# A change to a kernel

A Trainium2 kernel in Tile. Each change is traced through the code before it is run; then its result is given, and at the end why.

## The inputs

From the reference program:

~~~python
D_MODEL = 1024
BATCH = 1
SEQ = 256
DEPTH = 4
N_MIXERS = 3
HEAD_DIM = 64
RMS_EPS = 1e-6
SWA_Q_HEADS = D_MODEL // HEAD_DIM
SWA_KV_HEADS = SWA_Q_HEADS // 4
SWA_WINDOW = 128
ROPE_THETA = 150000.0
GLA_HEADS = 4
GLA_DK = D_MODEL // 2
GLA_DV = D_MODEL
GLA_RANK = 16
GLA_TAU = 16.0
GLA_CHUNK = 64
FOX_HEADS = D_MODEL // HEAD_DIM
FOX_BLOCK = 128
D_FF = -(-8 * D_MODEL // (3 * 256)) * 256
DEPTH_2 = 1
MIX_WIDTH = D_MODEL
WIDTH_A = MIX_WIDTH // 2
WIDTH_B = MIX_WIDTH - WIDTH_A
N_HEADS_A = WIDTH_A // HEAD_DIM
DIFF_V_DIM = 2 * HEAD_DIM
N_HEADS_B = WIDTH_B // DIFF_V_DIM
DILATED_PATTERNS = ((128, 1), (512, 4), (2048, 16))
D_FF_2 = 2816
CONV_WIDTH = 3
NUM_BUCKETS = 32
MAX_DISTANCE = 2048
N_BIAS_HEADS = N_HEADS_A + N_HEADS_B
Q_BLOCK = 128
EPS = 1e-6
NEG = -1e30
PROJ_WIDTH = 3 * WIDTH_A + 2 * N_HEADS_B * 2 * HEAD_DIM + WIDTH_B
_drawn_inputs = setup_inputs
def setup_inputs(seed=0):
    out = dict(first_inputs(seed))
    for name, value in second_inputs(seed + 1).items():
        if name != "x":
            out[name + "_2"] = value
    return out
def setup_inputs(seed=0):
    import zlib
    import numpy as np
    out = dict(_drawn_inputs(seed))
    spreads = {}
    factors = {'swa_sinks': 8.0,
     'gla_b_gate': 5.493,
     'gla_head_norm': 4.97,
     'q_norm_a_2': 8.0,
     'k_norm_a_2': 8.0,
     'q_norm_b_2': 6.807,
     'k_norm_b_2': 6.977,
     'lambda_q1_2': 3.159,
     'lambda_k1_2': 2.955,
     'lambda_q2_2': 16.102,
     'lambda_k2_2': 13.156,
     'conv_b_2': 5.098}
    for name, (base, spread) in spreads.items():
        noise = np.random.default_rng([zlib.crc32(name.encode()), seed]).standard_normal(out[name].shape)
        drawn = base * np.exp(spread * noise) if base else spread * noise
        out[name] = __import__('jax').numpy.asarray(drawn.astype(out[name].dtype))
    for name, factor in factors.items():
        out[name] = (out[name] * factor).astype(out[name].dtype)
    return out
~~~

## The kernel

This version passes the check below. Parts that the changes do not touch are left out, as marked.

~~~python
import math
from collections import deque
from contextlib import ExitStack
import numpy as np
import concourse.bass as bass
import concourse.tile as tile
from concourse import mybir
from concourse.bass import ds, ts
from concourse.masks import make_identity
from concourse._compat import with_exitstack
F32 = mybir.dt.float32
F32R = mybir.dt.float32r
# ... lines 13 to 15 left out
AF = mybir.ActivationFunctionType
ALU = mybir.AluOpType
AX = mybir.AxisListType
PSUM = bass.MemoryType.PSUM
# ... lines 20 to 25 stand in the diff
NF = FF // P
EPS = 1e-6
NEG = -1e30
LAMBDA_INIT = 0.8 - 0.6 * math.exp(-0.3 * 0)
NO_SYNC = mybir.DependencyInfo(mybir.DependencyClass.NoSync, mybir.DependencyReason.DATA)
EXP_FUNCS = (AF.Exp, AF.Ln)
SILU_FUNCS = (AF.Silu,)
PK, PN = 4, 256
CW = 2 * PK * PN
HEADS_IN_FLIGHT = 6
class Chunk:
    def __init__(self, src, a, b):
        self.src, self.a, self.b = src, a, b
        self.raw = None
        self.pieces = [Piece(self, k, min(a, k + PK)) for k in range(0, a, PK)]
class Piece:
    def __init__(self, chunk, k0, k1):
        self.chunk, self.k0, self.k1 = chunk, k0, k1
        self.users, self.hi, self.lo = 0, None, None
    def __call__(self, k, c=slice(None)):
        return self.hi[:, k - self.k0, c], self.lo[:, k - self.k0, c]
class AdaChunk:
    def __init__(self, src):
        self.src, self.users, self.raw = src, 0, None
class Head:
    def __init__(self, gen, ready=lambda: True, pre=None):
        self.gen, self.ready, self.pre = gen, ready, pre
@with_exitstack
def kernel_body(ctx: ExitStack, tc: tile.TileContext, I: dict, out: bass.AP, stop: int = 99):
    nc = tc.nc
    PE, ACT, DVE, POOL = nc.tensor, nc.scalar, nc.vector, nc.gpsimd
    N_RAW, N_PIECE, N_ADA = 3, 4, 3
    const = ctx.enter_context(tc.tile_pool(name="const", bufs=1))
    wraw = ctx.enter_context(tc.tile_pool(name="wraw", bufs=N_RAW))
    whi = ctx.enter_context(tc.tile_pool(name="whi", bufs=N_PIECE))
    wlo = ctx.enter_context(tc.tile_pool(name="wlo", bufs=N_PIECE))
    araw = ctx.enter_context(tc.tile_pool(name="araw", bufs=N_ADA))
    slab = ctx.enter_context(tc.tile_pool(name="slab", bufs=6))
    tmp = ctx.enter_context(tc.tile_pool(name="tmp", bufs=2))
# ... lines 65 to 67 left out
    uid = [0]
    def nm(s):
        uid[0] += 1
        return f"{s}_{uid[0]}"
# ... lines 72 to 78 stand in the diff
        return tm(list(shape), dtype, "k1")
    def sl_tile(shape, dtype, name):
        return slab.tile(shape, dtype, tag="slab", name=nm(name))
    table = [None]
    def act(out_, in_, func, **kw):
        cls = "exp" if func in EXP_FUNCS else "silu" if func in SILU_FUNCS else None
        if cls is not None and table[0] != cls:
            ACT.preload_act_table_set("natural_log_exp_and_others" if cls == "exp" else "silu_and_others")
            table[0] = cls
        return ACT.activation(out_, in_, func, **kw)
    units = []
    sides = []
    lane, lane_on = deque(), []
    def unit(fn, pieces=(), pump=True):
        for p in pieces:
            p.users += 1
        units.append((fn, list(pieces), pump))
    def spawn(gen):
        try:
            next(gen)
            sides.append(gen)
        except StopIteration:
            pass
    def advance(gens):
        for g in list(gens):
            try:
                next(g)
            except StopIteration:
                gens.remove(g)
# ... lines 108 to 121 left out
    def flush_sides():
        while sides:
            advance(sides)
# ... lines 125 to 131 left out
    def pump(splitting=True, weights=10 ** 6):
        moved = True
        while moved:
            moved = False
            raw_live[:] = [c for c in raw_live if any(q.hi is None for q in c.pieces)]
            if loads and len(raw_live) < N_RAW and n_loaded[0] < weights:
                n_loaded[0] += 1
                c = loads.popleft()
                c.raw = wraw.tile([P, c.a, c.b], F32, tag="raw", name=nm("raw"))
# ... lines 141 to 144 left out
            if ada_loads and len(ada_live) < N_ADA:
                c = ada_loads.popleft()
                c.raw = araw.tile([P, CW], F32, tag="ar", name=nm("ar"))
# ... lines 148 to 151 left out
            if splitting and splits and splits[0].chunk.raw is not None and len(piece_live) < N_PIECE:
                q = splits.popleft()
                n = q.k1 - q.k0
                q.hi = whi.tile([P, n, q.chunk.b], F32R, tag="hi", name=nm("hi"))
                q.lo = wlo.tile([P, n, q.chunk.b], F32R, tag="lo", name=nm("lo"))
# ... lines 157 to 163 left out
        for _, pieces, _ in units:
# ... lines 165 to 175 left out
        for fn, pieces, pmp in units:
# ... lines 177 to 187 left out
    ones = const.tile([P, P], F32, tag="ones", name="ones")
# ... lines 189 to 230 left out
    def pcol(name, k=0):
        c0 = col[name] + k
        return pT[:, c0:c0 + 1]
    def pcols(name, n, k=0):
        c0 = col[name] + k
        return pT[:, c0:c0 + n]
# ... lines 237 to 252 left out
    def turn_rows(t, pr):
        pt = ps("T")
        PE.transpose(pt[:, 0:P], pr, ident)
        DVE.tensor_copy(pT[:, t * P:(t + 1) * P], pt[:, 0:P])
    def mm3(o, st, mv, start, stop_):
        (sh, sl), (mh, ml) = st, mv
        PE.matmul(o, sh, mh, start=start, stop=False)
        PE.matmul(o, sh, ml, start=False, stop=False)
        PE.matmul(o, sl, mh, start=False, stop=stop_)
    def split(src, hi, lo):
        ACT.copy(hi, src)
# ... lines 264 to 270 stand in the diff
        yield
        yield
        pt = ps("T")
        for cb in range(4):
            PE.transpose(pt[:, cb * P:(cb + 1) * P], m[:, cb * P:(cb + 1) * P], ident)
        DVE.tensor_tensor(
            mods[l][:, b * 16:(b + 1) * 16].rearrange("p (g c) -> p g c", g=4),
# ... lines 278 to 281 left out
    def ada(n, pump=True):
        for _ in range(n):
            if not ada_queue:
                return
            l, b, kt = ada_queue.popleft()
            w, cname = ada_src[l]
            ch = AdaChunk(w[kt * P:(kt + 1) * P, b * CW:(b + 1) * CW])
            def emit(l=l, b=b, kt=kt, ch=ch, cname=cname):
                if b == 0 and kt == 0:
# ... lines 291 to 298 stand in the diff
                if kt == KT - 1:
# ... lines 300 to 324 stand in the diff
        DVE.tensor_tensor(r, y, y, op=ALU.mult)
        DVE.scalar_tensor_tensor(m, r, -0.5, m, op0=ALU.mult, op1=ALU.mult)
        DVE.scalar_tensor_tensor(r, m, 1.5, y, op0=ALU.add, op1=ALU.mult)
        return r
    def rstd_wide(ps_sum, n):
        w = ps_sum.shape[-1]
        m, yi, t = k1([P, w]), k1([P, w], I32), k1([P, w])
        DVE.tensor_scalar(m, ps_sum, 1.0 / n, EPS, op0=ALU.mult, op1=ALU.add)
        DVE.tensor_scalar(yi, m.bitcast(I32), 1, None, op0=ALU.arith_shift_right)
        DVE.tensor_scalar(yi, yi, -1.0, float(0x5F3759DF), op0=ALU.mult, op1=ALU.add)
        y = yi.bitcast(F32)
        for _ in range(3):
            DVE.scalar_tensor_tensor(t, y, -0.5, m, op0=ALU.mult, op1=ALU.mult)
# ... lines 338 to 403 stand in the diff
    def group_tm(c, evac):
        accs = {}
        for k, pc in enumerate(c.pieces):
            for tb in range(2):
                def emit(k=k, tb=tb, pc=pc):
                    if k == 0:
                        accs[tb] = ps("acc")
                    a = accs[tb][:, 0:c.b]
                    for kk in range(pc.k0, pc.k1):
                        mm3(a, h(kk, slice(tb * P, (tb + 1) * P)), pc(kk), kk == 0, kk == KT - 1)
# ... lines 414 to 427 stand in the diff
            if k == PK:
                drain()
            return mv(k)
# ... lines 431 to 438 stand in the diff
            accs = {}
            for n, ch in enumerate(src):
                for pc in ch.pieces:
                    for i in range(2):
                        def emit(n=n, pc=pc, i=i, c=c, accs=accs):
                            if n == 0 and pc.k0 == 0:
                                accs[i] = ps("acc")
                            a = accs[i][:, 0:S]
                            for kk in range(pc.k0, pc.k1):
                                g = 8 * n + kk
                                mm3(a, pc(kk, slice(i * P, (i + 1) * P)), av(g), g == 0, g == NF - 1)
                            if g == NF - 1:
                                ev(a, 2 * c + i)
                        unit(emit, [pc], pump=not (c == 3 and pc.k1 == NF % 8 and n == 2))
    def ffn_acts():
        st = {}
        def av(f):
            return st["t"][f // 4][:, 0, f % 4, :], st["t"][f // 4][:, 1, f % 4, :]
        def alloc():
            st["t"] = [sl_tile([P, 2, 4, S], F32R, "act") for _ in range(6)]
        return alloc, av
    def act_out(f, sg, u, av):
        a = tm([P, S], F32, "qr")
# ... lines 462 to 487 stand in the diff
        PE.matmul(s[:, 0:P], identb, causal, start=False, stop=True)
        PE.matmul(s[:, P:3 * P], qa(1), ka(2), start=True, stop=False)
        if mask_prev:
            PE.matmul(s[:, P:3 * P], identb, band, start=False, stop=True)
        else:
            PE.matmul(s[:, 2 * P:3 * P], identb, causal, start=False, stop=True)
        sl = (slice(0, P), slice(P, 3 * P))
# ... lines 495 to 524 left out
        pt = tm([P, 512], F32, "pt")
# ... lines 526 to 541 left out
        o["hi"] = sl_tile([P, KT, S], F32R, "ohi")
        o["lo"] = sl_tile([P, KT, S], F32R, "olo")
    cossin = const.tile([P, 2, S], F32, tag="cossin", name="cossin")
    sinks = const.tile([P, 32], F32, tag="sinks", name="sinks")
    def rope(a, scale, dst):
        rt = k1()
        for r in range(4):
            src = 32 * (r ^ 1)
            act(rt[32 * r:32 * r + 32, :], a[src:src + 32, :], AF.Copy, scale=scale if r % 2 else -scale)
        t1 = k1()
        DVE.scalar_tensor_tensor(t1, a, scale, cossin[:, 0, :], op0=ALU.mult, op1=ALU.mult)
# ... lines 553 to 559 stand in the diff
                st["kk"] = sl_tile([P, 4, S], F32, "kk")
                st["v"] = sl_tile([P, 2, PN], F32, "v")
                o_alloc(o)
            kr = k1()
            yield from rope(a, 1.0, kr)
            yield
            for e in range(2):
                for d in range(2):
                    (DVE.tensor_copy if d else ACT.copy)(
                        st["kk"][64 * d:64 * d + 64, 2 * t + e, :], kr[64 * e:64 * e + 64, :])
            yield
            yield
            done.add(("k", t))
# ... lines 573 to 579 left out
        def heads(g):
            for i in range(2):
                res = {}
                for e in range(2):
                    hd = 4 * g + 2 * i + e
                    sl = slice(64 * e, 64 * e + 64)
                    lane.append(Head(causal_head(
                        res, e,
                        lambda b, sl=sl, i=i: st["q", g][sl, i, b * P:(b + 1) * P],
                        lambda n, sl=sl: st["kk"][sl, g, 0:n * P],
                        True, sinks[:, li * 16 + hd:li * 16 + hd + 1],
                        lambda e, b: st["v"][:, b, g * 64:(g + 1) * 64],
                        lambda i=i: (o["hi"][:, 2 * g + i, :], o["lo"][:, 2 * g + i, :])),
                        lambda i=i: {("q", g, i), ("k", g // 2), "v"} <= done))
        def ev_q(i, a, g):
# ... lines 595 to 607 stand in the diff
        ada(2)
# ... lines 609 to 616 stand in the diff
        m = k1()
        DVE.tensor_scalar(m[0:n], a, bias, 0.0, op0=ALU.add, op1=ALU.min)
        act(ab[0:n], ab[0:n], AF.Exp, scale=-1.0)
        act(ab[0:n], ab[0:n], AF.Ln, bias=ones[0:n, 0:1])
        yield
# ... lines 622 to 640 stand in the diff
            o_alloc(o)
            lf = k1([16, S])
            lc = [tm([16, S], F32, "sq") for _ in range(2)]
            def chain():
                yield from log_sigmoid(lf, narrow_rows(), pT[0:16, col["bf"]:col["bf"] + 1], 16)
                yield
                DVE.tensor_tensor_scan(lc[0], ones[0:16, 0:1].to_broadcast([16, S]), lf, 0.0,
                                       op0=ALU.mult, op1=ALU.add)
                DVE.tensor_scalar_mul(lc[1], lc[0], -1.0)
                st["lc"] = lc
            spawn(chain())
        def qk_alloc(c):
            t = sl_tile([66, 2, 4, S], F32, "qk")
# ... lines 654 to 660 left out
        def ev_qk(e, i, a, c):
            if e == 0 and i == 0:
                qk_alloc(c)
                if c:
                    qk_rows(c)
            t = st["qk", c][e]
            for y in range(2):
                sl = slice(64 * y, 64 * y + 64)
                if e == 0:
                    ACT.activation(t[0:64, 2 * i + y, :], a[sl], AF.Copy, scale=0.125)
                else:
                    DVE.tensor_copy(t[0:64, 2 * i + y, :], a[sl])
            if e == 1 and i == 1:
                heads(c)
        def heads(c):
            for i in range(2):
                res = {}
                for e in range(2):
                    hl = 2 * i + e
                    lane.append(Head(causal_head(
                        res, e,
                        lambda b, hl=hl: st["qk", c][0][:, hl, b * P:(b + 1) * P],
                        lambda n, hl=hl: st["qk", c][1][:, hl, 0:n * P],
                        False, None,
                        lambda e, b, i=i: st["v"][:, b, (4 * c + 2 * i + e) * 64:(4 * c + 2 * i + e + 1) * 64],
                        lambda i=i: (o["hi"][:, 2 * c + i, :], o["lo"][:, 2 * c + i, :])),
                        lambda: {("v", c), ("rows", c)} <= done))
        def ev_v(tb, a, c):
# ... lines 689 to 708 stand in the diff
            st["q"], st["k"] = qk[:, 0], qk[:, 1]
            lb = sl_tile([P, 2, 4, S], F32, "lb")
            st["E"], st["b"] = lb[:, 0], lb[:, 1]
            qke = sl_tile([P, 2, 4, S], F32, "qke")
            st["qe"], st["ke"] = qke[:, 0], qke[:, 1]
            st["at"] = sl_tile([P, 4, 3, P], F32, "at")
            st["v"] = sl_tile([P, 2, D], F32, "v")
            st["sr"] = sl_tile([P, KT, S], F32, "sr")
            for hd in range(4):
                for bl in (0, 2):
# ... lines 719 to 725 stand in the diff
            def chain(hd):
                a = ps("S")
                PE.matmul(a[:, 0:S], wg[:, hd * P:(hd + 1) * P], al, start=True, stop=True)
                yield from log_sigmoid(ls[:, hd, :], a[:, 0:S], pcol("bgate", hd), P)
                for y in range(2):
                    sl = slice(y * P, (y + 1) * P)
                    DVE.tensor_tensor_scan(b[:, hd, sl], ones, ls[:, hd, sl], 0.0, op0=ALU.mult, op1=ALU.add)
# ... lines 733 to 738 left out
        def level_products(li):
            qe, ke = (st["q"], st["k"]) if li == 7 else (st["qe"], st["ke"])
            for hp in range(2):
                a = ps("S")
                for y in range(2):
                    hd = 2 * hp + y
                    for bl in range(2):
                        c0 = (2 * y + bl) * P
# ... lines 747 to 764 left out
            a = ps("S")
# ... lines 766 to 783 left out
        def ev_qk(e, i, a, c):
            if e == 0 and i == 0 and c == 0:
                alloc()
            if e == 0:
                ACT.activation(st["q"][:, 2 * c + i, :], a, AF.Copy, scale=float(np.float32(P ** -0.5)))
            else:
                DVE.tensor_copy(st["k"][:, 2 * c + i, :], a)
            if (e, i, c) == (1, 1, 1):
                st["qk"] = True
        def finish_head(hd):
# ... lines 794 to 801 left out
            sq = tm([P, 2, S], F32, "pt")
            ACT.activation(sq, os_, AF.Square)
            yield
            s2 = ps("S")
# ... lines 806 to 809 left out
            for e in range(2):
                t = tm([P, S], F32, "nt")
                DVE.scalar_tensor_tensor(t, os_[:, e, :], pcol("hnorm", e), r, op0=ALU.mult, op1=ALU.mult)
                t2 = k1()
                DVE.tensor_tensor(t2, t, st["sr"][:, 2 * hd + e, :], op=ALU.mult)
                split(t2, o["hi"][:, 2 * hd + e, :], o["lo"][:, 2 * hd + e, :])
        def start_heads():
            drain()
            act(st["sr"], st["sr"], AF.Silu)
# ... lines 819 to 826 stand in the diff
            group_tm(cols(w_in, D + c * PN),
                     lambda tb, a, c=c: ACT.copy(st["v"][:, tb, c * PN:(c + 1) * PN], a))
            ada(1)
        for c in range(4):
            group([cols(w_in, 2 * D + c * PN)],
# ... lines 832 to 839 stand in the diff
        yield
        vec = tm([12, 512], F32, "pt")
        DVE.tensor_tensor(vec, a[0:12, :], m_lg, op=ALU.add)
        nc.gpsimd.dma_start(bias_d, vec)
    def toeplitz(res, key, hd):
# ... lines 845 to 855 left out
        DVE.reduce_sum(ld, lp, axis=AX.X)
# ... lines 857 to 863 left out
        s = ps("S")
# ... lines 865 to 870 left out
        DVE.reduce_max(mx, p, axis=AX.X)
# ... lines 872 to 881 left out
    def transpose_full(p):
        t = ps("T")
        for kb in range(2):
            for n, qb in enumerate((1, 0)):
                PE.transpose(t[:, kb * S + qb * P:kb * S + (qb + 1) * P], p[:, n, kb * P:(kb + 1) * P], ident)
# ... lines 887 to 893 stand in the diff
            st["v"] = [v[:, 0], v[:, 1]]
            o_alloc(o)
            for name in ("q_norm_a_2", "q_norm_b_2"):
                g8[name] = tm([P, 1], F32, "g8" + name, 1)
                DVE.tensor_scalar_mul(g8[name], pcol(name), 0.125)
        def head_norm(a, gcol, dst, key):
            qs = tm([P, S], F32, "qs")
            ACT.copy(qs, a)
            sq = k1()
# ... lines 903 to 910 left out
        def ev_qk(e, i, a, part, c):
            if (part, c, e, i) == (0, 0, 0, 0):
                alloc()
            if e == 0 and i == 0:
                st["qk", part, c] = sl_tile([P, 2, 2, S], F32, "qk")
            sx = "ab"[part]
            gcol = pcol(f"k_norm_{sx}_2") if e else g8[f"q_norm_{sx}_2"]
            spawn(head_norm(a, gcol, st["qk", part, c][:, e, i, :], (part, c, e, i)))
        def ev_v(tb, a, part, c):
# ... lines 920 to 934 left out
        def ops(part, c, i, e):
            sl = slice(64 * e, 64 * e + 64)
            qk = st["qk", part, c]
            return (lambda b: qk[sl, 0, i, b * P:(b + 1) * P]), qk[sl, 1, i, :]
        def head_a(res, e, c, i):
            tp = res.pop(e)
            qa, ka = ops(0, c, i, e)
# ... lines 942 to 958 left out
        def head_b(res, e, c, i):
            hd = 2 * c + i
            qa, ka = ops(1, c, i, e)
# ... lines 962 to 972 left out
            pt = transpose_full(p0)
# ... lines 974 to 980 left out
            sq = k1()
# ... lines 982 to 984 left out
            PE.matmul(s2[:, 0:S], ones, sq, start=True, stop=True)
            r = rstd_wide(s2[:, 0:S], P)
            t = tm([P, S], F32, "nt")
            DVE.scalar_tensor_tensor(t, os_, pcol("subln"), r, op0=ALU.mult, op1=ALU.mult)
# ... lines 989 to 1005 stand in the diff
            y = tm([P, S], F32, "p")
            ACT.activation(y, a, AF.Identity, bias=pcol("convb", f), scale=pcol("convw", 44 + f))
            DVE.scalar_tensor_tensor(y[:, 1:S], a[:, 0:S - 1], pcol("convw", f), y[:, 1:S],
                                     op0=ALU.mult, op1=ALU.add)
            DVE.scalar_tensor_tensor(y[:, 0:S - 1], a[:, 1:S], pcol("convw", 88 + f), y[:, 0:S - 1],
                                     op0=ALU.mult, op1=ALU.add)
            return y
        def ev_v(ci, i, a, f):
# ... lines 1014 to 1016 left out
        def ev_g(ci, i, a, f):
            def chain():
                g = conv(a, NF + f)
                yield
                sg = tm([P, S], F32, "pt")
                act(sg, g, AF.Silu)
                yield from act_out(f, sg, vals.pop(f), av)
            spawn(chain())
# ... lines 1025 to 1035 stand in the diff
    load_rows(0, prs[:, 0, :], nc.sync)
    xr = sl_tile([P, 2, D], F32, "xr")
# ... lines 1038 to 1048 stand in the diff
        load_rows(t, prs[:, t, :], nc.gpsimd)
    nc.gpsimd.dma_start(lmf, I["lmask"])
    m_oh, m_rb = misc[0:32, 0:512], misc[0:32, 1536:1548]
    m_lg, m_lv = misc[0:12, 512:1024], misc[:, 1024:1280].rearrange("p (n d) -> p n d", n=4)
    nc.gpsimd.dma_start(m_oh, I["onehot"])
    nc.gpsimd.dma_start(m_rb, I["rel_bias_2"])
    nc.gpsimd.dma_start(m_lg, I["logc"])
    for n, name in enumerate(("lambda_q1_2", "lambda_k1_2", "lambda_q2_2", "lambda_k2_2")):
        nc.gpsimd.dma_start(m_lv[:, n, :], I[name][0].partition_broadcast(P))
    def load_x():
        for j in range(KT):
            pt = ps("T")
# ... lines 1061 to 1068 stand in the diff
            turn_rows(t, prs[:, t, :])
            yield
        DVE.tensor_copy(lmask, lmf)
        yield
# ... lines 1073 to 1075 left out
    def finish():
        for tb in range(2):
            for hf in range(2):
                pt = ps("T")
                for y in range(4):
                    PE.transpose(pt[:, y * P:(y + 1) * P], x[:, hf * 4 + y, tb * P:(tb + 1) * P], ident)
# ... lines 1082 to 1125 stand in the diff
    f = np.float32
    inv = (1.0 / np.power(f(150000.0), np.arange(0, 64, 2, dtype=f) / f(64))).astype(f)
    ang = (np.arange(S, dtype=f)[:, None] * inv[None, :]).astype(f)
    fr = np.arange(P) % 32
    cossin = np.stack([np.cos(ang.astype(np.float64)).T[fr],
                       np.sin(ang.astype(np.float64)).T[fr]], 1).astype(f)
    lmask = np.zeros((P, 8, P), f)
    a, b = np.arange(P)[:, None], np.arange(P)[None, :]
    for li in range(7):
# ... lines 1135 to 1173 left out
~~~

## The check

Each version is built for the chip and then run in the instruction-level simulator with its race detector on. The run must end, and the outputs must be finite and agree with the reference within bounds. A version can fail by a data race, a semaphore race, a deadlock, NaN or inf, wrong values, a read of memory that it has not written, or a refusal by the build. The simulator fills memory that was never written with NaN and refuses most reads of bytes that still belong to an earlier tile. Tile gives a tile its slot at its first write; tiles of one tag take their slots in the order in which the code first writes them, while other ready work may be reordered; a deadlock over slots is found when the kernel is built.

## Change 1, to the kernel above

~~~diff
--- before.py
+++ after.py
@@ -20,6 +20,7 @@
 DRAM = bass.MemoryType.DRAM
 P = 128
 S = 256
+SX = S + 2
 D = 1024
 KT = D // P
 FF = 2816
@@ -72,7 +73,7 @@
     PS_BUFS = {"acc": 3, "S": 2, "T": 2, "ada": 1}
     def ps(tag):
         return psum.tile([P, 512], F32, tag=tag, name=nm(tag), bufs=PS_BUFS[tag])
-    TM_BUFS = {"k1": 8, "p": 5, "pt": 4, "qr": 3, "nt": 3, "qs": 3, "sq": 2, "ssq": 2, "adam": 1}
+    TM_BUFS = {"k1": 8, "p": 5, "pt": 4, "qr": 3, "nt": 2, "qs": 3, "sq": 2, "ssx": 2, "ssf": 2, "adam": 1}
     def tm(shape, dtype, tag, bufs=2):
         return tmp.tile(shape, dtype, tag=tag, name=nm(tag), bufs=TM_BUFS.get(tag, bufs))
     def k1(shape=(P, S), dtype=F32):
@@ -264,7 +265,7 @@
         DVE.tensor_tensor(lo, src, hi.bitcast(F32), op=ALU.subtract)
     ada_src = [(I["ada_w"][i], "c") for i in range(4)] + [(I["w_ada_2"][0], "c_2")]
     ada_queue = deque((l, b, kt) for l in range(5) for b in range(3) for kt in range(KT))
-    mods, ada_acc, cact = {}, {}, {}
+    mods, ada_acc, cact, crep = {}, {}, {}, {}
     def ada_evac(l, b, acc):
         m = tm([P, 512], F32, "adam")
         ACT.copy(m, acc)
@@ -291,8 +292,11 @@
                     mods[l] = const.tile([P, 48], F32, tag="mod", name=nm("mod"), bufs=2)
                 if kt == 0:
                     ada_acc[0] = ps("ada")
+                    if (l, b) in ((0, 0), (4, 0)):
+                        crep[0] = const.tile([P, KT, 32], F32, tag="crep", name=nm("crep"))
+                        DVE.tensor_copy(crep[0], cact[cname].unsqueeze(2).to_broadcast([P, KT, 32]))
                 acc = ada_acc[0]
-                cl = cact[cname][:, kt, :]
+                cl = crep[0][:, kt, :]
                 for g in range(4):
                     PE.matmul(acc[32 * g:32 * g + 32, :], cl, ch.raw[:, g * 512:(g + 1) * 512],
                               start=(kt == 0), stop=(kt == KT - 1))
@@ -300,25 +304,23 @@
                     spawn(ada_evac(l, b, acc))
             unit(emit, [ch], pump)
     x = const.tile([P, KT, S], F32, tag="x", name="x")
-    hhi = const.tile([P, KT, S], F32R, tag="hhi", name="hhi")
-    hlo = const.tile([P, KT, S], F32R, tag="hlo", name="hlo")
+    hhi = const.tile([P, KT, SX], F32R, tag="hhi", name="hhi")
+    hlo = const.tile([P, KT, SX], F32R, tag="hlo", name="hlo")
     ssq = {}
-    def stat(j):
-        sq = tm([P, S], F32, "sq")
-        if j < KT - 1:
-            ACT.activation(sq, x[:, j, :], AF.Square)
-            yield
-        else:
-            DVE.tensor_tensor(sq, x[:, j, :], x[:, j, :], op=ALU.mult)
-        if j == 0:
-            ssq["prev"] = sq
-        else:
-            a = tm([P, S], F32, "ssq")
-            DVE.tensor_tensor(a, ssq["prev"], sq, op=ALU.add)
-            ssq["prev"] = a
-    def rstd(ps_sum, n):
+    def stat(j, key="x", scale=1.0):
+        tag = "ssx" if key == "x" else "qs"
+        sq = tm([P, S], F32, "sq" if j else tag)
+        ACT.activation(sq, x[:, j, :], AF.Square, scale=scale)
+        yield
+        if j:
+            a = tm([P, S], F32, tag)
+            DVE.tensor_tensor(a, ssq[key], sq, op=ALU.add)
+            sq = a
+        ssq[key] = sq
+    def rstd(ps_sum, n, r=None):
         w = ps_sum.shape[-1]
-        r, m, y = k1([P, w]), k1([P, w]), k1([P, w])
+        m, y = k1([P, w]), k1([P, w])
+        r = k1([P, w]) if r is None else r
         act(r, ps_sum, AF.Ln, bias=eps_t, scale=1.0 / n)
         DVE.tensor_scalar(m, ps_sum, 1.0 / n, EPS, op0=ALU.mult, op1=ALU.add)
         act(y, r, AF.Exp, scale=-0.5)
@@ -338,66 +340,113 @@
             DVE.tensor_tensor(t, t, y, op=ALU.mult)
             DVE.scalar_tensor_tensor(y, t, 1.5, y, op0=ALU.add, op1=ALU.mult)
         return y
-    def x_rstd():
-        flush_sides()
+    def x_sum(key="x"):
         s = ps("T")
-        PE.matmul(s[:, 0:S], ones, ssq["prev"], start=True, stop=True)
-        return rstd(s[:, 0:S], D)
-    def norm_mod(gname, goff, l, which, before, after, mode=False):
-        st = {}
-        def stats():
+        PE.matmul(s[:, 0:S], ones, ssq[key], start=True, stop=True)
+        return s[:, 0:S]
+    class Norm:
+        def __init__(self, gname, goff, l, which, final=None):
+            self.gname, self.goff, self.l, self.which, self.final = gname, goff, l, which, final
+        def prepare(self):
             flush_sides()
-            gs = tm([P, KT], F32, "gs", 2)
-            DVE.scalar_tensor_tensor(gs, mods[l][:, (which + 1) * KT:(which + 2) * KT], 1.0,
-                                     pcols(gname, KT, goff), op0=ALU.add, op1=ALU.mult)
-            st["gs"] = gs
-        def make_h():
-            gs, r = st["gs"], st["r"]
-            sh = mods[l][:, which * KT:(which + 1) * KT]
+            m = mods[self.l]
+            self.gs = tm([P, KT], F32, "gs", 2)
+            DVE.scalar_tensor_tensor(self.gs, m[:, (self.which + 1) * KT:(self.which + 2) * KT], 1.0,
+                                     pcols(self.gname, KT, self.goff), op0=ALU.add, op1=ALU.mult)
+            if self.final:
+                DVE.tensor_tensor(self.gs, self.gs, pcols(self.final, KT), op=ALU.mult)
+            self.sh = sh = m[:, self.which * KT:(self.which + 1) * KT]
+            for e in range(2):
+                ACT.copy(hhi[:, :, S + e], sh)
+                DVE.tensor_tensor(hlo[:, :, S + e], sh, hhi[:, :, S + e].bitcast(F32), op=ALU.subtract)
+        def raw(self, j):
+            spawn(stat(j))
+            if self.final:
+                spawn(stat(j, "f", pcol(self.final, j)))
+            def chain():
+                ACT.activation(hhi[:, j, 0:S], x[:, j, :], AF.Copy, scale=self.gs[:, j:j + 1])
+                yield
+                DVE.scalar_tensor_tensor(hlo[:, j, 0:S], x[:, j, :], self.gs[:, j:j + 1],
+                                         hhi[:, j, 0:S].bitcast(F32), op0=ALU.mult, op1=ALU.subtract)
+            spawn(chain())
+        def stats(self):
+            flush_sides()
+            self.r = r = tm([P, SX], F32, "r")
+            POOL.memset(r[:, S:SX], 1.0)
+            s = x_sum()
+            if self.final:
+                self.r1 = r1 = tm([P, S], F32, "r")
+                rstd(s, D, r1)
+                m = k1()
+                DVE.tensor_tensor(m, r1, r1, op=ALU.mult)
+                DVE.tensor_tensor(m, m, x_sum("f"), op=ALU.mult)
+                rstd(m, D, r[:, 0:S])
+                DVE.tensor_tensor(r[:, 0:S], r[:, 0:S], r1, op=ALU.mult)
+            else:
+                rstd(s, D, r[:, 0:S])
+        def scaled(self, a, n=P):
+            t = k1([P, SX])
+            DVE.tensor_tensor(t[0:n], a[0:n, 0:SX], self.r[0:n], op=ALU.mult)
+            return t[0:n, 0:S], t[0:n, S:S + 1]
+        def whole(self, a, then, n=P):
+            t, b = self.scaled(a, n)
+            def chain():
+                ACT.activation(t, t, AF.Identity, bias=b)
+                yield
+                yield
+                then(t)
+            spawn(chain())
+        def make(self, j0, j1):
             ts = {}
-            for j in range(KT + 1):
-                if j < KT:
+            for j in range(j0, j1 + 1):
+                if j < j1:
                     t = ts[j] = tm([P, S], F32, "nt")
-                    DVE.scalar_tensor_tensor(t, x[:, j, :], gs[:, j:j + 1], r, op0=ALU.mult, op1=ALU.mult)
-                    ACT.activation(hhi[:, j, :], t, AF.Identity, bias=sh[:, j:j + 1])
-                if j:
-                    DVE.scalar_tensor_tensor(hlo[:, j - 1, :], ts.pop(j - 1), sh[:, j - 1:j],
-                                             hhi[:, j - 1, :].bitcast(F32), op0=ALU.add, op1=ALU.subtract)
-        def rs():
-            st["r"] = x_rstd()
-        if mode:
-            unit(rs, pump=mode)
-            ada(before + after, mode)
-            unit(lambda: (stats(), make_h()), pump=False)
-            return
-        ada(before, mode)
-        unit(lambda: (stats(), rs()), pump=False)
-        ada(after, False)
-        unit(make_h, pump=False)
-    def h(j, sl=slice(None)):
+                    DVE.scalar_tensor_tensor(t, x[:, j, :], self.gs[:, j:j + 1], self.r[:, 0:S],
+                                             op0=ALU.mult, op1=ALU.mult)
+                    ACT.activation(hhi[:, j, 0:S], t, AF.Identity, bias=self.sh[:, j:j + 1])
+                if j > j0:
+                    DVE.scalar_tensor_tensor(hlo[:, j - 1, 0:S], ts.pop(j - 1), self.sh[:, j - 1:j],
+                                             hhi[:, j - 1, 0:S].bitcast(F32), op0=ALU.add, op1=ALU.subtract)
+        def final_x(self, j):
+            DVE.scalar_tensor_tensor(x[:, j, :], x[:, j, :], pcol(self.final, j), self.r1,
+                                     op0=ALU.mult, op1=ALU.mult)
+    def hx(j):
+        return hhi[:, j, :], hlo[:, j, :]
+    def h(j, sl=slice(0, S)):
         return hhi[:, j, sl], hlo[:, j, sl]
     def cols(w, c0, n=PN):
         return Chunk(w[:, c0:c0 + n].rearrange("(kt p) n -> p kt n", p=P), KT, n)
-    def group(chunks, evac, mv=h, last=False):
+    def group(chunks, evac, mv=h, last=False, norm=None, first=False, switch=False):
         accs = {}
-        n = max(len(c[1]) if isinstance(c, tuple) else len(c.pieces) for c in chunks)
-        for k in range(n):
+        wide = SX if norm else S
+        mv = hx if norm else mv
+        n = max(len(c.pieces) for c in chunks)
+        steps = [(k, 0, PK) for k in range(n)]
+        if first and switch:
+            steps[-1:] = [(n - 1, 0, 2), (n - 1, 2, PK)]
+        for si, (k, ka, kb) in enumerate(steps):
+            end = si == len(steps) - 1
             for ci, c in enumerate(chunks):
                 pc = c.pieces[k]
                 for i in range(2):
-                    def emit(k=k, ci=ci, i=i, pc=pc):
-                        if k == 0:
+                    def emit(si=si, ka=ka, kb=kb, ci=ci, i=i, pc=pc, end=end):
+                        if si == 0:
                             accs[ci, i] = ps("T" if len(chunks) > 1 and (ci, i) == (1, 1) else "acc")
-                        a = accs[ci, i][:, 0:S]
-                        for kk in range(pc.k0, pc.k1):
+                        a = accs[ci, i][:, 0:wide]
+                        for kk in range(pc.k0 + ka, min(pc.k1, pc.k0 + kb)):
                             mm3(a, pc(kk, slice(i * P, (i + 1) * P)), mv(kk),
                                 kk == 0, kk == chunks[ci].a - 1)
-                        if k == n - 1:
+                        if end:
                             evac(ci, i, a)
-                    unit(emit, [pc], pump=not (last and k == n - 1))
-    def groups(chunks, together, evac):
+                    unit(emit, [pc], pump=not (last and end))
+            if first and si == 0:
+                unit(norm.stats)
+            if switch:
+                lo, hi = k * PK + ka, k * PK + kb
+                unit(lambda lo=lo, hi=hi: norm.make(lo, hi))
+    def groups(chunks, together, evac, **kw):
         if together:
-            group(chunks, evac)
+            group(chunks, evac, **kw)
         else:
             for ci, c in enumerate(chunks):
                 group([c], lambda _, i, a, ci=ci: evac(ci, i, a))
@@ -414,14 +463,17 @@
                     if k == len(c.pieces) - 1:
                         evac(tb, a)
                 unit(emit, [pc])
-    def x_evac(l, which):
+    def x_evac(l, which, nxt):
         def f(a, j):
+            if nxt and j == 0:
+                nxt.prepare()
             g = mods[l][:, which * KT + j:which * KT + j + 1]
             DVE.scalar_tensor_tensor(x[:, j, :], a, g, x[:, j, :], op0=ALU.mult, op1=ALU.add)
-            spawn(stat(j))
+            if nxt:
+                nxt.raw(j)
         return f
-    def out_proj(w, o, l, which):
-        ev = x_evac(l, which)
+    def out_proj(w, o, l, which, nxt):
+        ev = x_evac(l, which, nxt)
         def mv(k):
             return o["hi"][:, k, :], o["lo"][:, k, :]
         def mv2(k):
@@ -431,8 +483,8 @@
         group([cols(w, 0), cols(w, PN)], lambda ci, i, a: ev(a, 2 * ci + i), mv2)
         for c in (2, 3):
             group([cols(w, c * PN)], lambda ci, i, a, c=c: ev(a, 2 * c + i), mv, c == 3)
-    def down_proj(w, av, l, which):
-        ev = x_evac(l, which)
+    def down_proj(w, av, l, which, nxt):
+        ev = x_evac(l, which, nxt)
         for c in range(4):
             src = [Chunk(w[k0 * P:min(NF, k0 + 8) * P, c * PN:(c + 1) * PN].rearrange("(kt p) n -> p kt n", p=P),
                          min(8, NF - k0), PN) for k0 in range(0, NF, 8)]
@@ -462,26 +514,33 @@
         DVE.tensor_tensor(a, sg, u, op=ALU.mult)
         yield
         split(a, *av(f))
-    def ffn(w_gu, w_down, l, ada_at):
+    def ffn(w_gu, w_down, l, norm, nxt, ada_at):
         alloc, av = ffn_acts()
         sgs = {}
         def ev_g(ci, i, a, f):
             if f == 0:
                 alloc()
+            t, b = norm.scaled(a)
             sg = tm([P, S], F32, "pt")
-            act(sg, a, AF.Silu)
+            act(sg, t, AF.Silu, bias=b)
             sgs[f] = sg
         def ev_u(ci, i, a, f):
-            spawn(act_out(f, sgs.pop(f), a, av))
+            t, b = norm.scaled(a)
+            def chain():
+                y = tm([P, S], F32, "qr")
+                DVE.scalar_tensor_tensor(y, t, b, sgs.pop(f), op0=ALU.add, op1=ALU.mult)
+                yield
+                split(y, *av(f))
+            spawn(chain())
         for c in range(NF // 2):
             g, u = cols(w_gu, c * PN), cols(w_gu, FF + c * PN)
             if c == 0:
-                group([g, u], lambda ci, i, a: (ev_u if ci else ev_g)(ci, i, a, i))
+                group([g, u], lambda ci, i, a: (ev_u if ci else ev_g)(ci, i, a, i), norm=norm, first=True)
             else:
-                group([g], lambda ci, i, a, c=c: ev_g(ci, i, a, 2 * c + i))
-                group([u], lambda ci, i, a, c=c: ev_u(ci, i, a, 2 * c + i))
+                group([g], lambda ci, i, a, c=c: ev_g(ci, i, a, 2 * c + i), norm=norm)
+                group([u], lambda ci, i, a, c=c: ev_u(ci, i, a, 2 * c + i), norm=norm)
             ada(ada_at.get(c, 0))
-        down_proj(w_down, av, l, 5)
+        down_proj(w_down, av, l, 5, nxt)
     def softmax_pT(res, e, qa, ka, mask_prev, sink):
         s = ps("S")
         PE.matmul(s[:, 0:P], qa(0), ka(1), start=True, stop=False)
@@ -553,7 +612,7 @@
         yield
         DVE.tensor_tensor(rt, rt, cossin[:, 1, :], op=ALU.mult)
         DVE.tensor_tensor(dst, t1, rt, op=ALU.add)
-    def swa(w_in, w_o, l, li):
+    def swa(w_in, w_o, l, li, norm, nxt):
         st, o, done = {}, {}, set()
         def k_tile(a, t):
             if t == 0:
@@ -595,13 +654,14 @@
             spawn(q_tile(a, g, i))
             if i == 1:
                 heads(g)
-        group([cols(w_in, 1024), cols(w_in, 0)],
-              lambda ci, i, a: ev_q(i, a, 0) if ci else spawn(k_tile(a, i)))
-        ada(2)
         def ev_v(tb, a):
             ACT.copy(st["v"][:, tb, :], a)
             if tb == 1:
                 done.add("v")
+        group([cols(w_in, 1024), cols(w_in, 0)],
+              lambda ci, i, a: norm.whole(a, lambda t: ev_q(i, t, 0) if ci else spawn(k_tile(t, i))),
+              norm=norm, first=True, switch=True)
+        ada(2)
         group_tm(cols(w_in, 1280), ev_v)
         if l == 0:
             unit(lambda: spawn(load_rest()))
@@ -609,8 +669,9 @@
         for g in range(1, 4):
             group([cols(w_in, g * PN)], lambda ci, i, a, g=g: ev_q(i, a, g))
             ada(2)
-        ada(6 if l == 0 else 2)
-        out_proj(w_o, o, l, 2)
+        while ada_queue and ada_queue[0][0] == l:
+            ada(1)
+        out_proj(w_o, o, l, 2, nxt)
     def log_sigmoid(o, a, bias, n):
         ab = k1()
         ACT.activation(ab[0:n], a, AF.Abs, bias=bias)
@@ -622,19 +683,20 @@
         DVE.tensor_tensor(o, m[0:n], ab[0:n], op=ALU.subtract)
     narrow = {}
     def narrow_load(w, c0):
-        wf = k1([P, KT, 16])
-        nc.sync.dma_start(wf, w[:, c0:c0 + 16].rearrange("(kt p) n -> p kt n", p=P))
-        wh = k1([P, 2, KT, 16], F32R)
+        narrow["f"] = wf = tm([P, KT, 16], F32, "qs")
+        nc.gpsimd.dma_start(wf, w[:, c0:c0 + 16].rearrange("(kt p) n -> p kt n", p=P))
+    def narrow_split():
+        wf = narrow["f"]
+        narrow["w"] = wh = tm([P, 2, KT, 16], F32R, "qs")
         ACT.copy(wh[:, 0], wf)
         DVE.tensor_tensor(wh[:, 1], wf, wh[:, 0].bitcast(F32), op=ALU.subtract)
-        narrow["w"] = wh
     def narrow_rows():
         a = ps("acc")
         wh = narrow["w"]
         for j in range(KT):
             mm3(a[0:16, 0:S], (wh[:, 0, j, :], wh[:, 1, j, :]), h(j), j == 0, j == KT - 1)
         return a[0:16, 0:S]
-    def fox(w_in, w_o, l):
+    def fox(w_in, w_o, l, norm, nxt):
         st, o, done = {}, {}, set()
         def gate():
             st["v"] = sl_tile([P, 2, D], F32, "v")
@@ -689,20 +751,26 @@
             ACT.copy(st["v"][:, tb, c * PN:(c + 1) * PN], a)
             if tb == 1:
                 done.add(("v", c))
-        unit(lambda: narrow_load(w_in, 3072))
+        def qk(c):
+            return [cols(w_in, c * PN), cols(w_in, D + c * PN)]
+        unit(narrow_split, pump=False)
+        group(qk(0), lambda ci, i, a: norm.whole(a, lambda t: ev_qk(ci, i, t, 0)), norm=norm, first=True, switch=True)
+        ada(2)
         for c in range(4):
-            groups([cols(w_in, c * PN), cols(w_in, D + c * PN)], c == 0,
-                   lambda ci, i, a, c=c: ev_qk(ci, i, a, c))
-            if c == 0:
+            if c:
+                for ci, ch in enumerate(qk(c)):
+                    group([ch], lambda _, i, a, ci=ci, c=c: ev_qk(ci, i, a, c))
+            else:
                 unit(gate)
             group_tm(cols(w_in, 2 * D + c * PN), lambda tb, a, c=c: ev_v(tb, a, c))
             if c == 0:
                 unit(lambda: (flush_sides(), qk_rows(0)))
-            ada(3 if c == 3 else 2)
-        ada(5)
-        out_proj(w_o, o, l, 2)
+            ada(3)
+        while ada_queue and ada_queue[0][0] == l:
+            ada(1)
+        out_proj(w_o, o, l, 2, nxt)
     lmask = const.tile([P, 8, P], U8, tag="lmask", name="lmask")
-    def gla(w_in, w_gate, w_o, l):
+    def gla(w_in, w_gate, w_o, l, norm, nxt):
         st, o = {}, {}
         def alloc():
             qk = sl_tile([P, 2, 4, S], F32, "qk")
@@ -719,7 +787,7 @@
                     POOL.memset(st["at"][:, hd, bl, :], 0.0)
         def gate():
             wg = tm([16, 512], F32, "p")
-            nc.sync.dma_start(wg, w_gate)
+            nc.gpsimd.dma_start(wg, w_gate)
             al = k1([16, S])
             ACT.copy(al, narrow_rows())
             ls, b = st["E"], st["b"]
@@ -819,8 +887,10 @@
             o_alloc(o)
             for hd in range(4):
                 lane.append(Head(finish_head(hd)))
-        unit(lambda: narrow_load(w_in, 3072))
-        group([cols(w_in, 0), cols(w_in, 512)], lambda ci, i, a: ev_qk(ci, i, a, 0))
+        unit(narrow_split, pump=False)
+        group([cols(w_in, 0), cols(w_in, 512)], lambda ci, i, a: norm.whole(a, lambda t: ev_qk(ci, i, t, 0)),
+              norm=norm, first=True, switch=True)
+        ada(2)
         unit(gate)
         group([cols(w_in, PN), cols(w_in, 512 + PN)], lambda ci, i, a: ev_qk(ci, i, a, 1))
         for c in range(4):
@@ -832,8 +902,9 @@
                   lambda ci, i, a, c=c: ACT.copy(st["sr"][:, 2 * c + i, :], a))
             ada(1)
         unit(start_heads)
-        ada(6)
-        out_proj(w_o, o, l, 2)
+        while ada_queue and ada_queue[0][0] == l:
+            ada(1)
+        out_proj(w_o, o, l, 2, nxt)
     def bias_rows():
         a = ps("T")
         PE.matmul(a[0:12, :], m_rb, m_oh, start=True, stop=True)
@@ -887,7 +958,7 @@
         pt = tm([P, 512], F32, "pt")
         ACT.copy(pt, t)
         return pt
-    def second_mixer(w_in, w_out, l):
+    def second_mixer(w_in, w_out, l, norm, nxt):
         st, o, done, g8 = {}, {}, set(), {}
         def alloc():
             v = sl_tile([P, 2, 2, 512], F32, "v")
@@ -989,17 +1060,24 @@
             t2 = k1()
             DVE.tensor_scalar_mul(t2, t, 1.0 - LAMBDA_INIT)
             split(t2, o["hi"][:, 4 + hd, :], o["lo"][:, 4 + hd, :])
+        def qk(part, c):
+            return [cols(w_in, 1536 * part + c * PN), cols(w_in, 1536 * part + 512 + c * PN)]
+        group(qk(0, 0), lambda ci, i, a: norm.whole(a, lambda t: ev_qk(ci, i, t, 0, 0)),
+              norm=norm, first=True, switch=True)
+        ada(1)
         for part in range(2):
-            base = 1536 * part
             for c in range(2):
-                groups([cols(w_in, base + c * PN), cols(w_in, base + 512 + c * PN)], part == c == 0,
-                       lambda ci, i, a, part=part, c=c: ev_qk(ci, i, a, part, c))
-                group_tm(cols(w_in, base + 1024 + c * PN),
+                if part or c:
+                    for ci, ch in enumerate(qk(part, c)):
+                        group([ch], lambda _, i, a, ci=ci, part=part, c=c: ev_qk(ci, i, a, part, c))
+                group_tm(cols(w_in, 1536 * part + 1024 + c * PN),
                          lambda tb, a, part=part, c=c: ev_v(tb, a, part, c))
+                for j in range(2):
+                    unit(lambda j=4 * part + 2 * c + j: norm.final_x(j))
                 ada(2)
-        ada(8)
-        out_proj(w_out, o, l, 2)
-    def conv_ffn(w_up, w_down, l):
+        ada(len(ada_queue))
+        out_proj(w_out, o, l, 2, nxt)
+    def conv_ffn(w_up, w_down, l, norm):
         alloc, av = ffn_acts()
         vals = {}
         def conv(a, f):
@@ -1025,11 +1103,12 @@
         for c in range(NF // 2):
             v, g = cols(w_up, c * PN), cols(w_up, FF + c * PN)
             if c == 0:
-                group([v, g], lambda ci, i, a: (ev_g if ci else ev_v)(ci, i, a, i))
+                group([v, g], lambda ci, i, a: norm.whole(a, lambda t: (ev_g if ci else ev_v)(ci, i, t, i)),
+                      norm=norm, first=True, switch=True)
             else:
                 group([v], lambda ci, i, a, c=c: ev_v(ci, i, a, 2 * c + i))
                 group([g], lambda ci, i, a, c=c: ev_g(ci, i, a, 2 * c + i))
-        down_proj(w_down, av, l, 5)
+        down_proj(w_down, av, l, 5, None)
     early = sl_tile([P, 16, P], F32, "early")
     prs, lmf = early[:, 0:NPT, :], early[:, 8:16, :]
     misc = sl_tile([P, 2048], F32, "misc")
@@ -1038,11 +1117,9 @@
     nc.scalar.dma_start(xr, I["x"][0].rearrange("(t p) d -> p t d", p=P))
     turn_rows(0, prs[:, 0, :])
     for name in ("c", "c_2"):
-        ca = tm([P, KT], F32, "ca", 2)
+        ca = const.tile([P, KT], F32, tag="ca" + name, name=nm("ca"))
         act(ca, pcols(name, KT), AF.Silu)
-        cr = const.tile([P, KT, 32], F32, tag="crep" + name, name="crep" + name)
-        DVE.tensor_copy(cr, ca.unsqueeze(2).to_broadcast([P, KT, 32]))
-        cact[name] = cr
+        cact[name] = ca
     nc.gpsimd.dma_start(cossin, I["cossin"])
     nc.gpsimd.dma_start(sinks, I["swa_sinks"].rearrange("l h -> (l h)").partition_broadcast(P))
     for t in range(1, NPT):
@@ -1061,8 +1138,6 @@
             for tb in range(2):
                 PE.transpose(pt[:, tb * P:(tb + 1) * P], xr[:, tb, j * P:(j + 1) * P], ident)
             ACT.copy(x[:, j, :], pt[:, 0:S])
-            spawn(stat(j))
-            advance(sides)
     bias_d = dram.tile([12, 512], F32, tag="bias", name="bias_d")
     def load_rest():
         for t in range(1, NPT):
@@ -1082,44 +1157,34 @@
                 t = tm([P, 512], F32, "pt")
                 ACT.copy(t, pt)
                 nc.sync.dma_start(out[0, tb * P:(tb + 1) * P, hf * 512:(hf + 1) * 512], t)
-    for l in range(4):
-        if l >= stop:
-            break
-        if l == 0:
-            ada(3, 0)
-            unit(load_x, pump=0)
-            norm_mod("gain", 0, l, 0, 2, 3, 2)
+    def raw_x():
+        norms[0].prepare()
+        for j in range(KT):
+            norms[0].raw(j)
+            advance(sides)
+    norms = []
+    for l in range(min(stop, 4)):
+        norms.append(Norm("gain", 2 * l * KT, l, 0))
+        norms.append(Norm("gain", (2 * l + 1) * KT, l, 3))
+    norms += [Norm("n1", 0, 4, 0, "final"), Norm("n2", 0, 4, 3)] if stop >= 5 else [None]
+    ada(3, 0)
+    unit(load_x, pump=0)
+    ada(5, 2)
+    unit(raw_x, pump=False)
+    for l in range(min(stop, 4)):
+        n1, n2, n3 = norms[2 * l:2 * l + 3]
+        if l in (0, 3):
+            swa(I["swa_w_in"][l // 3], I["swa_w_o"][l // 3], l, l // 3, n1, n2)
+        elif l == 1:
+            gla(I["gla_w_in"][0], I["gla_w_gate_up"][0], I["gla_w_o"][0], l, n1, n2)
         else:
-            norm_mod("gain", (2 * l) * KT, l, 0, 1, 2)
-        if l in (0, 3):
-            swa(I["swa_w_in"][l // 3], I["swa_w_o"][l // 3], l, l // 3)
-        elif l == 1:
-            gla(I["gla_w_in"][0], I["gla_w_gate_up"][0], I["gla_w_o"][0], l)
-        else:
-            fox(I["fox_w_in"][0], I["fox_w_o"][0], l)
-        while ada_queue[0][0] == l:
-            ada(1)
-        norm_mod("gain", (2 * l + 1) * KT, l, 3, 1, 2)
-        ffn(I["ffn_w_gu"][l], I["ffn_w_down"][l], l, {c: 1 for c in (1, 3, 5, 7, 9)})
+            fox(I["fox_w_in"][0], I["fox_w_o"][0], l, n1, n2)
+        for w in ([I["gla_w_in"][0]], [I["fox_w_in"][0]], [], [])[l]:
+            unit(lambda w=w: narrow_load(w, 3072))
+        ffn(I["ffn_w_gu"][l], I["ffn_w_down"][l], l, n2, n3, {c: 1 for c in range(1, 9)})
     if stop >= 5:
-        fr = {}
-        def final_stats():
-            fr["r"] = x_rstd()
-        def final_scale():
-            for j in range(KT):
-                DVE.scalar_tensor_tensor(x[:, j, :], x[:, j, :], pcol("final", j), fr["r"],
-                                         op0=ALU.mult, op1=ALU.mult)
-                spawn(stat(j))
-                advance(sides)
-        ada(1, False)
-        unit(final_stats, pump=False)
-        ada(3, False)
-        unit(final_scale, pump=False)
-        norm_mod("n1", 0, 4, 0, 2, 2)
-        second_mixer(I["w_in_2"][0], I["w_out_2"][0], 4)
-        ada(len(ada_queue))
-        norm_mod("n2", 0, 4, 3, 0, 0)
-        conv_ffn(I["w_up_2"][0], I["w_down_2"][0], 4)
+        second_mixer(I["w_in_2"][0], I["w_out_2"][0], 4, norms[8], norms[9])
+        conv_ffn(I["w_up_2"][0], I["w_down_2"][0], 4, norms[9])
     unit(lambda: (flush_sides(), finish()))
     run_units()
 def _constants():
~~~

### Trace

1. Hunks in order.
- `SX = S + 2` = 258.
- TM_BUFS: `nt` 3 to 2; `ssq` replaced by `ssx`; `ssf` is listed.
- `ada`: one `crep` const tile [P,8,32], rebuilt at (0,0) and (4,0).
- `hhi`/`hlo` widen to 258; `stat` takes a key and scale; `rstd` takes an output.
- `Norm` replaces `norm_mod`: raw operand, stats, scaling of PSUM, `make`.
- `group` gains `norm/first/switch` and a split last step.
- `x_evac`, `out_proj`, `down_proj` take `nxt`.
- `ffn`, `swa`, `fox`, `gla`, `second_mixer`, `conv_ffn` take norms; narrow weights move to `qs` and the gpsimd queue.
- `ca` tiles become const; the driver builds `norms`.

2. Algebra of the raw operand. Columns 0..255 of `hhi+hlo` hold x·gs; columns 256, 257 hold `sh`. The product has W·(x·gs) and W·sh. `r` holds rstd in 0:S and `POOL.memset(r[:, S:SX], 1.0)` in the tail, so `t[:, S:S+1]` is W·sh unscaled. `whole` adds it by `bias=b`; in `ffn`, Silu takes `bias=b` and `(t + b) * sg` gives the up product. This equals the old h.

3. Shapes and legality. 258 fp32 columns fit a 512-column bank, as the Trainium skill's PSUM page requires of one matmul. `DVE.tensor_tensor(t[0:n], a[0:n, 0:SX], self.r[0:n])` has one PSUM input. The memset is on SBUF, so GpSimd is allowed. In `m * x_sum("f")` one input is PSUM. `AF.Copy` and `AF.Square` with a [P,1] scale: the ScalarE page allows scale as an immediate or a [128,1] pointer, and `conv` already uses a pointer scale with Identity. No builder line printed forbids it for Copy; a small doubt remains.

4. Step bounds. For 8 row tiles, n = 2, PK = 4. With switch, steps are (0,0,4), (1,0,2), (1,2,4). Matmuls cover kk 0..3, 4..5, 6..7; start at kk==0, stop at kk==7. `make` runs 0..4, 4..6, 6..8, each after the matmuls that read those raw tiles. `end` is true at the third step only. Each step's units carry `[pc]`, so `users` counts both halves of the second piece.

5. Is a raw tile read before its write? `raw(j)` writes hhi at spawn and hlo after one advance. Step 0 reads j = 0..3, evacuated in c = 0, 1 of the projection, many units earlier. Tiles 4..7 are read after `unit(norm.stats)`, whose first line is `flush_sides()`. In `raw_x` each j is followed by `advance(sides)`. Tail columns come from `prepare`, at j == 0. This closes.

6. `make` with two `nt` slots: t0 written, t1 written, t0 read for hlo 0, t2 takes t0's slot. At most two are live. `finish_head` uses each `nt` immediately. Other `nt` users among the left-out lines cannot be counted.

7. Modulations. b = 0 fills columns 0..15, which is shift and scale for which = 0. Prologue: 3 + 5 = 8 steps, so b = 0 of layer 0 is complete; `prepare` flushes the evacuation. Each ffn issues c in 1..8, again 8, before `down_proj` calls `nxt.prepare()`. The `while` loops finish the layer before `out_proj`; layer 4 uses `ada(len(ada_queue))`. `g = mods[...]` at j == 0 is formed after `prepare`. Two `mod` slots hold layers l and l+1.

8. `crep`: bufs default 1. At (4,0), kt 0, the second tile's copy waits for layer 3's matmuls, all emitted earlier; `cl` is taken inside `emit`, so it names the current tile. `cact` tiles stay in const. This closes.

9. `stat`: j = 0 puts the square into `ssx` (or `qs` for "f"); j > 0 puts it in `sq` and the sum in a new `ssx`. Previous and new sums use two slots. For "f", `qs` has three; no narrow load occurs in l = 3's ffn (list `[]`), and the head_norm copies come after `x_sum("f")` has read the sum. Two `sq` per evacuation in the final norm fit two slots; a third square waits on a DVE add that depends on no later `sq`.

10. Final norm. sum("f") = Σ(x·final)², times r1², over D plus EPS: the mean square of the final-normed x. r = r2·r1 and gs includes `final`. `final_x` rescales x for j = 4·part+2·c+{0,1} = 0..7, after every `make` has read raw x and before `out_proj`. r1 sits in the second `r` slot until the last `final_x`.

11. PSUM slots. The two-chunk first group holds three `acc` and one `T`; `x_sum` takes the other `T`. For the final norm, `s` is fully read by `rstd(s, D, r1)` before `x_sum("f")` takes a `T`. No cycle.

12. Does `whole`'s delay break later code? Callbacks run two resumes after the evacuation, in spawn order. In `gla`, `gate` needs `st["E"]` from `alloc`; between the first evacuation and `gate` stand three evacuations, a `make` and two ada units. Whether every unit advances the sides is left out (177 to 187), but the delay is small against six units. In `fox`, `flush_sides()` precedes `qk_rows(0)` and heads wait on `done`. In `swa`, `st["v"]` is used a whole `group_tm` later.

13. `k1` slots, eight. In `swa`, four T tiles, then per rope `rt` and `t1`; `kr` gets a slot only at its write. Were all four chains in the same phase, before the last rope's `t1` six earlier temps, T3 and its `rt` would fill eight and `t1` reads T3: a possible cycle. But evacuations are in separate units, so chains are staggered: T0 is dead when T2 or T3 is written, and about six are live. It closes provided units advance the sides.

14. Narrow weights. Loaded at ffn start into `qs`, split at the mixer's start, read by `narrow_rows` in `gate` after `make(6, 8)`; `h` now slices 0:S, normalised. The right weights are chosen: layer 0's ffn loads gla's, layer 1's loads fox's.

15. Space: `r` adds 2,064 bytes, hhi/hlo 128, k1 64; one `crep` (1,024) and one `nt` (1,024) go. Net a few hundred bytes before padding. The total cannot be formed from the printed lines.

16. Weighing. No certain fault was found. The riskiest new access is the raw `hlo` read by step-0 and later matmuls, closed by the advances after each `raw` and by `flush_sides()` in `stats`. Residual risks are k1 slots under an unseen advance rate and space. The forecast is a pass.

Verdict before the run: it passes the check (chance of passing: 72 in 100).

### Result

The version passed the check.

## Why change 1 passed

A near version deadlocked:

~~~text
DeadlockException: Deadlock detected!
Tile qr_2778_16334 (needed by I-16335, InstDMACopy from kernel.py::919) is waiting for a slot of tag 'qr' of pool 'tmp' (bufs=3); all of that tag's slots are held by qr_2761_16292, qr_2762_16294, qr_2771_16315.
Tile raw_2614_15405 (needed by I-15406, InstDMACopy from kernel.py::142) is waiting for a slot of tag 'raw' of pool 'wraw' (bufs=3); all of that tag's slots are held by raw_2590_15216, raw_2597_15276, raw_2602_15334.
Tile sq_2608_15391 (needed by I-15392, InstActivation from kernel.py::312) is waiting for a slot of tag 'sq' of pool 'tmp' (bufs=2); all of that tag's slots are held by sq_2606_15378, sq_2607_15380.
[cut]
~~~

From that version to this one:

~~~diff
--- before.py
+++ after.py
@@ -309,13 +309,13 @@
     ssq = {}
     def stat(j, key="x", scale=1.0):
-        sq = tm([P, S], F32, "sq")
+        tag = "ssx" if key == "x" else "qs"
+        sq = tm([P, S], F32, "sq" if j else tag)
         ACT.activation(sq, x[:, j, :], AF.Square, scale=scale)
         yield
-        if j == 0:
-            ssq[key] = sq
-        else:
-            a = tm([P, S], F32, "ssx" if key == "x" else "qs")
+        if j:
+            a = tm([P, S], F32, tag)
             DVE.tensor_tensor(a, ssq[key], sq, op=ALU.add)
-            ssq[key] = a
+            sq = a
+        ssq[key] = sq
     def rstd(ps_sum, n, r=None):
         w = ps_sum.shape[-1]
~~~

The easiest place to break is the statistics of the fused final norm. There `raw(j)` runs `spawn(stat(j))` and `spawn(stat(j, "f", pcol(self.final, j)))`, so two running sums share the tag `sq`, which has two slots.

In the near version the j = 0 square always came from `sq` and was kept as `ssq[key]`. With keys "x" and "f", both slots then held first squares. Each is freed only by the j = 1 add of its key, and that add also reads a new `sq` square, which has no slot: a cycle. The message fits: `sq_2608_15391`, wanted by an InstActivation, waits while `sq_2606_15378` and `sq_2607_15380` hold the tag. It does not name the j values, so that pairing is likely. The `raw` and `qr` waits are likely consequences.

This version writes `sq = tm([P, S], F32, "sq" if j else tag)`. First squares go to `ssx` (two slots) or `qs` (three). Every `sq` tile that `stat` writes is then read only by its own add, `DVE.tensor_tensor(a, ssq[key], sq, op=ALU.add)`, which needs no later `sq`.

The rule is the slot rule stated under the check, a slot at the first write, seen in the message and the code. The near version gives no program, so nothing reaches a chip.

The trace in hindsight. The forecast was right. Step 9 decided it: "j = 0 puts the square into `ssx` (or `qs` for "f")", and a waiting third square depends on no later `sq`. That is exactly what the near version lacked.

Recounted: 258 columns, `r` 2,064 bytes, `hhi`/`hlo` 128, `k1` 64, eight prologue `ada` steps.

Steps 12 and 13 rested on left-out lines, the rate at which units advance the sides; step 6 left other `nt` users uncounted and step 15 could form no total. The pass settles these for this build, along with step 3's doubt over a pointer scale on `AF.Copy`.

To carry over. When a second running sum is added over a shared temporary tag, count the first terms that stay live as sums, and check that a slot remains for the next term that must be written before any of them is freed.
